# A change to a kernel

A Trainium2 kernel in Tile. Each change is traced through the code before it is run; then its result is given, and at the end why.

## The inputs

From the reference program:

~~~python
D_MODEL = 1024
BATCH = 1
SEQ = 1024
DEPTH = 1
DEC_BATCH = 8
DEC_SEQ = 1
PAST_LEN = 8192
PAGE_SIZE = 128
META = 16
CHUNK = 64
CONV_W = 4
M_HEADS = 4
M_DK = 128
M_DV = 256
G_HEADS = 8
G_DK = 128
G_DV = 128
M_QK = M_HEADS * M_DK
M_V = M_HEADS * M_DV
G_QK = G_HEADS * G_DK
G_V = G_HEADS * G_DV
D_MIX = M_V + G_V
CONV_CH = 2 * G_QK + G_V
IN_SIZES = (M_QK, M_QK, M_V, M_V, M_V, M_HEADS, M_HEADS, G_QK, G_QK, G_V, G_V, G_HEADS, G_HEADS)
IN_COLS = sum(IN_SIZES)
IN_SPLITS = tuple(int(s) for s in np.cumsum(IN_SIZES)[:-1])
EPS = 1e-6
kernel_name = "hymba_mlstm_gdn_decoder_step"
_drawn_inputs = setup_inputs
def setup_inputs(seed: int = 0) -> dict:
    key = jax.random.key(seed)
    ks = jax.random.split(key, 20)
    nrm = jax.random.normal
    dt = jnp.exp(jax.random.uniform(ks[17], (DEPTH, G_HEADS), minval=np.log(1e-3), maxval=np.log(1e-1)))
    return {
        "x_prompt": nrm(ks[0], (BATCH, SEQ, D_MODEL), jnp.float32),
        "x_sample": nrm(ks[1], (DEC_BATCH, DEC_SEQ, D_MODEL), jnp.float32),
        "state_mlstm_C": 0.1 * nrm(ks[2], (DEPTH, DEC_BATCH, M_HEADS, M_DK, M_DV), jnp.float32),
        "state_mlstm_n": 0.5 * nrm(ks[3], (DEPTH, DEC_BATCH, M_HEADS, M_DK), jnp.float32),
        "state_mlstm_m": 0.5 * nrm(ks[4], (DEPTH, DEC_BATCH, M_HEADS), jnp.float32),
        "state_gdn_S": 0.1 * nrm(ks[5], (DEPTH, DEC_BATCH, G_HEADS, G_DK, G_DV), jnp.float32),
        "state_gdn_conv": nrm(ks[6], (DEPTH, DEC_BATCH, CONV_W - 1, CONV_CH), jnp.float32),
        "meta_tokens": nrm(ks[7], (META, D_MODEL), jnp.float32),
        "norm_w": 1.0 + 0.05 * nrm(ks[8], (DEPTH, D_MODEL), jnp.float32),
        "w_in": nrm(ks[9], (DEPTH, D_MODEL, IN_COLS), jnp.float32) * D_MODEL ** -0.5,
        "b_igate": -2.0 + 0.1 * nrm(ks[10], (DEPTH, M_HEADS), jnp.float32),
        "b_fgate": 3.0 + 0.5 * nrm(ks[11], (DEPTH, M_HEADS), jnp.float32),
        "w_mlstm_norm": 1.0 + 0.05 * nrm(ks[12], (DEPTH, M_V), jnp.float32),
        "conv_w": nrm(ks[13], (DEPTH, CONV_W, CONV_CH), jnp.float32) * CONV_W ** -0.5,
        "a_log": jnp.log(jax.random.uniform(ks[14], (DEPTH, G_HEADS), minval=1.0, maxval=16.0)),
        "dt_bias": dt + jnp.log(-jnp.expm1(-dt)),
        "w_gdn_norm": 1.0 + 0.05 * nrm(ks[15], (DEPTH, G_DV), jnp.float32),
        "w_out": nrm(ks[16], (DEPTH, D_MIX, D_MODEL), jnp.float32) * D_MIX ** -0.5,
        "final_norm_w": 1.0 + 0.05 * nrm(ks[18], (D_MODEL,), jnp.float32),
    }
def setup_inputs(seed=0):
    import zlib
    import numpy as np
    out = dict(_drawn_inputs(seed))
    spreads = {}
    factors = {'w_mlstm_norm': 5.292, 'w_gdn_norm': 2.735}
    for name, (base, spread) in spreads.items():
        noise = np.random.default_rng([zlib.crc32(name.encode()), seed]).standard_normal(out[name].shape)
        drawn = base * np.exp(spread * noise) if base else spread * noise
        out[name] = __import__('jax').numpy.asarray(drawn.astype(out[name].dtype))
    for name, factor in factors.items():
        out[name] = (out[name] * factor).astype(out[name].dtype)
    return out
~~~

## The kernel

This version passes the check below. Parts that the changes do not touch are left out, as marked.

~~~python
from bisect import bisect_right
from contextlib import ExitStack
import numpy as np
import concourse.bacc as bacc
import concourse.bass as bass
import concourse.tile as tile
from concourse import mybir
from concourse._compat import with_exitstack
from concourse.bass_utils import run_bass_kernel_spmd
F32 = mybir.dt.float32
F32R = mybir.dt.float32r
I32 = mybir.dt.int32
AF = mybir.ActivationFunctionType
ALU = mybir.AluOpType
PSUM = bass.MemoryType.PSUM
DRAM = bass.MemoryType.DRAM
P = 128
D = 1024
KT = D // P
META = 16
SEQ = 1024
NS = 8
TP = META + SEQ
NT = TP + NS
MH, GH = 4, 8
NCH = 1 + SEQ // P
EPS = 1e-6
BIG = 1e30
MDK = 128.0
BLOCKS_ALL = [(0, 350), (350, 350), (700, 348)]
BLOCKS_Q = [(META - 4, 346), (META + 342, 346), (META + 688, 344)]
BLOCKS_FIRST = [(0, 272), (272, 258), (530, 260), (790, 258)]
BLOCKS_GATE = [(16, 344), (360, 344), (704, 344)]
QM, KM, VM, OM, ZM, IM, FM = 0, 512, 1024, 2048, 3072, 4096, 4100
QG, KG, VG, ZG, BG, AG = 4104, 5128, 6152, 7176, 8200, 8208
WSPLIT = [slice(0, 3), slice(3, 6), slice(6, 8)]
class Engine:
    def __init__(self, plan, name, eng):
        self._plan, self._name, self._eng = plan, name, eng
    def __getattr__(self, op):
        f = getattr(self._eng, op)
        def call(*args, **kw):
            r = f(*args, **kw)
            extra = kw.pop("accum_out", None)
            aps = [x for x in (*args, *kw.values()) if hasattr(x, "tensor")]
            self._plan.note(self._name, op, aps[0], aps[1:], extra, kw.get("op") == ALU.pow)
            return r
        return call
class Plan:
    LAT, SLACK, DMA, POOL, QUEUED = 0.2, 1.0, 2.5, 1.0, 8
    SELF = dict(pe=0.0, dve=0.127, act=0.142, pool=0.102)
    def __init__(self):
        self.clock = dict.fromkeys(("pe", "dve", "act", "pool", "sp", "gen", "dma"), 0.0)
        self.done, self.place, self.read = {}, {}, {}
        self.psum, self.last = set(), {}
        self.ports, self.tiled = ([], []), False
        self.banks, self.dmas = {}, [0.0] * self.QUEUED
        self.threads, self.parts, self.old, self.war = [], {}, {}, set()
    def key(self, x):
        name = x.tensor.name
        if name not in self.parts:
            return name
        pitch, size = self.parts[name]
        return name, x.offset % pitch // size
    def split(self, t, size, old=None):
        pitch = t.ap[0][0] if old is not None else 1 << 40
        self.parts[t.tensor.name] = pitch, size
        if old:
            for i in range(pitch // size + 1):
                self.read[t.tensor.name, i] = self.read.get(old, 0.0)
    def note(self, eng, op, out, ins, extra, power):
        def free(x):
            return int(np.prod(x.shape[1:]))
# ... lines 74 to 137 left out
    def shares(self, op, out, ins):
        if any(self.key(x) in self.psum for x in (*ins, out)):
            return False
        return sum(int(np.prod(x.shape[1:])) > 1 for x in ins) > 1 or op in ("tensor_copy", "tensor_scalar", "memset")
    def when(self, x, wait):
        t, e = self.done.get(self.key(x), (0.0, ""))
        return t + (self.DMA if e == "dma" else wait + self.POOL * (e == "pool"))
    def take(self, tag, bufs, t):
        names, name = self.banks.setdefault(tag, [""] * bufs), self.key(t)
        self.psum.add(name)
        self.last[name] = self.last.get(names[-bufs], (0.0, ""))
        names.append(name)
    def room(self, tag, bufs):
        names = self.banks.get(tag)
        return self.last.get(names[-bufs], (0.0, ""))[0] + self.LAT if names else 0.0
    def add(self, gen, wait=0.45):
        self.threads.append([gen, 0.0, wait])
    def at(self, t):
        x = t[1]
        if callable(x):
            if not x():
                return None
            t[1] = x = 0.0
        return self.clock[x] - self.SLACK if isinstance(x, str) else x
    def step(self, t):
        try:
            x = next(t[0])
        except StopIteration:
            return False
        if isinstance(x, tuple):
            t[1] = self.done.get(self.key(x[0]), (0.0, ""))[0] + x[1]
        else:
            t[1] = 0.0 if x is None else x if callable(x) or isinstance(x, (str, float)) else self.when(x, t[2])
        return True
    @staticmethod
    def run_of(x):
        n = 1
        for stride, k in reversed(x.ap[1:]):
            if stride != n:
                break
            n *= k
        return n
    def run(self, filler):
        fill = [filler, 0.0, self.LAT]
        while fill or self.threads:
            now, first = self.clock["pe"], None
            for t in self.threads + ([fill] if fill else []):
                at = self.at(t)
                if at is not None and (first is None or at < first[0]):
                    first = at, t
                    if at <= now:
                        break
            assert first, "no thread can go on"
            at, t = first
            self.clock["pe"] = max(now, at)
            if not self.step(t):
                if t is fill:
                    fill = None
                else:
                    self.threads.remove(t)
class Ring:
    def __init__(self, plan, make, bufs):
        self.plan, self.make, self.idle, self.names = plan, make, list(range(bufs)), {}
    def can(self, k=1):
        return len(self.idle) >= k
    def get(self, *args):
        i = self.idle.pop(0)
        t, read = self.make(i, *args), self.plan.read
        self.old, self.names[i] = self.names.get(i), t.tensor.name
        read[t.tensor.name] = self.plan.old[t.tensor.name] = read.get(self.old, 0.0) + self.plan.LAT
        return i, t
    def free(self, i):
        self.idle.append(i)
SCRATCH = 1024
GRAIN = 4
LOADW = 0.3
ISPLIT = (8, 10, 12)
RISE = (4, 6, 3)
MERGE = 0.5
SAMPLE = 1.5
ZS = (1, 2, 2, 0, 1, 1, 0, 1)
def weight_tiles():
    t = []
    for h in range(GH):
        t += [QG + P * h, KG + P * h, VG + P * h]
    for h in range(MH):
        t += [QM + P * h, KM + P * h, VM + 2 * P * h, VM + 2 * P * h + P]
    t += [ZG + P * h for h in range(GH)]
    for j in range(2 * MH):
        t += [OM + P * j, ZM + P * j]
    return t
def chunk(c):
    return (0, META) if c == 0 else (META + P * (c - 1), P)
@with_exitstack
def hymba_kernel(ctx: ExitStack, tc: tile.TileContext, a: dict, o: dict):
# ... lines 233 to 238 left out
    cp = ctx.enter_context(tc.tile_pool(name="cp", bufs=1))
    dr = ctx.enter_context(tc.tile_pool(name="dr", bufs=1, space=DRAM))
    ps = ctx.enter_context(tc.tile_pool(name="ps", bufs=4, space=PSUM))
    BANKS = dict(pj=2, s=4, k=2)
    def bank(tag, name):
        t = ps.tile([P, 512], F32, tag=tag, name=name, bufs=BANKS[tag])
        plan.take(tag, BANKS[tag], t)
        return t
    def room(tag):
        return plan.room(tag, BANKS[tag])
    def pst(name):
        return bank("s", name)
    def pst2(name):
        return bank("k", name)
    ident = cp.tile([P, P], F32, name="ident")
    cst = cp.tile([P, 3, P], F32, name="cst")
    triu, mneg, sel = (cst[:, i, :] for i in range(3))
    prm = cp.tile([P, 120], F32, name="prm")
    nw, wmn, wgn, gbias, cw = prm[:, 0:8], prm[:, 8:16], prm[:, 16:17], prm[:, 17:18], prm[:, 18:114]
    m16, neg16 = prm[:, 114:115], prm[:, 115:116]
    ones = cp.tile([P, P], F32, name="ones")
    mhalf = cp.tile([P, 8], F32, name="mhalf")
    pool.memset(mhalf, -0.5)
    phalf = cp.tile([P, NCH], F32, name="phalf")
    alog = cp.tile([P, GH], F32, name="alog")
    xp = ctx.enter_context(tc.tile_pool(name="xp", bufs=1))
    xht = xp.tile([P, 32 * 264], F32R, tag="xh", name="xht")
    xlt = xp.tile([P, 32 * 264], F32R, tag="xl", name="xlt")
    xh, xl = (t[:, 0 : KT * NT].rearrange("p (k t) -> p k t", k=KT) for t in (xht, xlt))
    wp = ctx.enter_context(tc.tile_pool(name="wp", bufs=2))
    wrs = []
    def load_w(src, name, wr=None):
        if wr is None:
            wr = wp.tile([P, KT, P], F32, tag="wr", name=f"wr{name}")
            plan.read[wr.tensor.name] = plan.read.get(wrs[-2], 0.0) if len(wrs) > 1 else 0.0
            wrs.append(wr.tensor.name)
        sp.dma_start(wr, src)
        hl = []
        def split(ks, part, eng=dve):
            if not hl:
                hl.extend(wp.tile([P, KT, P], F32R, tag=f"w{i}", name=f"w{i}{name}") for i in "hl")
            wh, wl = hl
            if part == 0:
                act.copy(wh[:, ks], wr[:, ks])
            else:
                eng.tensor_tensor(out=wl[:, ks], in0=wr[:, ks], in1=wh[:, ks].bitcast(F32), op=ALU.subtract)
        return hl, split, wr
    def product(pt, n, wh, wl, xs, start=True, stop=True, apart=False):
        kinds = [(wh, 0), (wh, 1)] + ([] if wl is None else [(wl, 0)])
        terms = [(kk, *kind) for kind in kinds for kk in range(KT)] if apart else [(kk, *kind) for kk in range(KT) for kind in kinds]
        for k, (kk, w_, i) in enumerate(terms):
            pe.matmul(pt[:, 0:n], w_[:, kk, :], xs(kk)[i], start=start and k == 0, stop=stop and k == len(terms) - 1)
            if k % GRAIN == GRAIN - 1:
                yield None
    def project(name, block, b, hl, evac, need=None, end=None, apart=False):
        (c0, n), (wh, wl) = block, hl
        ks = [i for i in range(NCH) if chunk(i)[0] < c0 + n and sum(chunk(i)) > c0]
        yield lambda: all(("xc", i) in done for i in ks)
        yield max(xdone[i] for i in ks)
        yield lambda: pjs[0] - pjs[1] < 2
        yield room("pj")
        pt = bank("pj", f"pj{name}_{b}")
        pjs[0] += 1
        yield from product(pt, n, wh, wl, lambda kk: (xh[:, kk, c0 : c0 + n], xl[:, kk, c0 : c0 + n]), apart=apart)
        evacq.append((need, lambda: evac(pt, c0, n), end))
        flush()
    pjs, evacq = [0, 0], []
    def ready():
        return bool(evacq) and (evacq[0][0] is None or evacq[0][0]())
    def flush():
        while ready():
            need, evac, end = evacq.pop(0)
            pjs[1] += 1
            evac()
            if end:
                end()
    def late_evacs():
        while not (("x",) in done and not evacq):
            yield lambda: ready() or ("x",) in done and not evacq
            flush()
    def project_all(jobs, hls):
        evacs = []
        for b, block in enumerate(jobs[0]["blocks"]):
            for i, it in enumerate(jobs):
                if b == 0:
                    yield has("split") if len(jobs) > 1 and i else None
                    if hls[i][1] is not None:
                        yield hls[i][1]
                    if it["cond"]:
                        yield it["cond"]
                    evacs.append(it["evac"]())
                last = b == len(it["blocks"]) - 1
                yield from project(it["name"], block, b, hls[i], evacs[i], it.get("need"), it["end"] if last else None, len(jobs) > 1 and b == 0)
    gp = ctx.enter_context(tc.tile_pool(name="gp", bufs=1))
    rows_d = dr.tile([2, 12 * NCH, P], F32, name="rows_d")
    sgate_d = dr.tile([NS, 28], F32, name="sgate_d")
    ngc = gp.tile([P, NCH, GH], F32, name="ngc")
    egc = gp.tile([P, NCH, GH], F32, name="egc")
    negc = gp.tile([P, NCH, GH], F32, name="negc")
    ews = gp.tile([P, NCH, GH], F32, name="ews")
    egend = gp.tile([P, NCH, GH], F32, name="egend")
    bq = gp.tile([P, NCH + 1, GH], F32, name="bq")
    cc = gp.tile([P, NCH, MH], F32, name="cc")
    mt = gp.tile([P, MH, NCH + 1], F32, name="mt")
    dec = gp.tile([P, NCH, MH], F32, name="dec")
    ws = gp.tile([P, NCH, MH], F32, name="ws")
    em = gp.tile([P, NCH, MH], F32, name="em")
    sgb = gp.tile([P, NS, 28], F32, name="sgb")
    wk = ctx.enter_context(tc.tile_pool(name="wk", bufs=2))
    ebuf = []
    for i in range(2):
        ebuf.append(gp.tile([P, 8, P], F32, name=f"ebuf{i}"))
    db = gp.tile([P, 8, P], F32, name="db")
    wa = gp.tile([P, 4, P], F32, name="wa")
    wb = gp.tile([P, 4, P], F32, name="wb")
    hst = gp.tile([P, GH + MH, 8], F32, name="hst")
    usam = gp.tile([P, 24, NS], F32, name="usam")
    pcv = gp.tile([P, 24, 3], F32, name="pcv")
    h_d = dr.tile([GH + 2 * MH, P, 8, P], F32, name="h_d")
    hs = gp.tile([P, 16, NS], F32, name="hs")
    def w(tag, shape, name, bufs=2):
        return wk.tile([P] + shape, F32, tag=tag, name=name, bufs=bufs)
    def ring(tag, bufs):
        tags = [f"{tag}{i}" for i in range(bufs)] + ["B", "E"]
        return Ring(plan, lambda i, shape, name, dt=F32: wk.tile([P] + shape, dt, tag=tags[i], name=name, bufs=1), bufs)
    r_cr = ring("cr", 6)
    r_kq, r_v, r_gm, r_N = ring("kq", 3), ring("v", 4), ring("gm", 3), ring("N", 2)
    done = set()
    def has(*key):
        return lambda: key in done
    junk0, xjunk = (e.rearrange("p a b -> p (a b)") for e in (ebuf[1], ebuf[0]))
    xs, xdone = [], {}
# ... lines 371 to 373 left out
    nrow = wk.tile([1, D], F32, tag="tmp", name="nrow", bufs=1)
    wgr = wp.tile([P, KT, P], F32, tag="wr", name="wrg")
    wgh_ = wk.tile([P, KT, P], F32R, tag="B", name="whg", bufs=1)
    wrs.append(wgr.tensor.name)
    n0 = META + NS
    dve.memset(ones, 1.0)
    act.dma_start(nrow, a["norm_w"].unsqueeze(0))
    sp.dma_start(xs[1][2], a["x_p"][0:P, :])
    act.dma_start(xs[0][2][0:META], a["meta"])
    act.dma_start(xs[0][2][META:n0], a["x_s"])
    act.dma_start(ident, a["cst"][:, 0])
    sp.dma_start(xs[2][2], a["x_p"][P : 2 * P, :])
    act.activation(warm[:, 0:1], mhalf[:, 0:1], AF.Tanh)
    sp.dma_start(prm, a["prm"])
    sp.dma_start(wgr, a["w_gate"])
# ... lines 389 to 398 left out
    def x_sum(i, eng):
        n, xt = n0 if i == 0 else P, xs[i][2]
        ss = w("xss", [2], f"xss{i}", NCH + 1)
        if eng is dve:
            dve.scalar_tensor_tensor(
                out=xjunk[0:n], in0=xt[0:n], scalar=1.0 / D, in1=xt[0:n], op0=ALU.mult, op1=ALU.mult, accum_out=ss[0:n, 0:1])
        else:
            act.activation(junk0[0:n], xt[0:n], AF.Square, scale=D ** -0.5, accum_out=ss[0:n, 0:1])
        pool.tensor_scalar(ss[0:n, 0:1], ss[0:n, 0:1], EPS, None, op0=ALU.add)
        pool.tensor_tensor(out=ss[0:n, 1:2], in0=ss[0:n, 0:1], in1=mhalf[0:n, 0:1], op=ALU.pow)
        return ss
    def x_norm(i, ss):
        xt = xs[i][2]
        ends = []
        for j in range(2):
            half = slice(512 * j, 512 * j + 512)
            dve.scalar_tensor_tensor(out=xt[:, half], in0=xt[:, half], scalar=ss[:, 1:2], in1=nwb[j], op0=ALU.mult, op1=ALU.mult)
            ends.append(plan.done[xt.tensor.name][0] + 0.3)
        return ends
    def x_turn(i, j):
        xt = xs[i][2]
        pt = pst(f"xtp{i}_{j}").rearrange("p (k t) -> p k t", k=4)
        for k in range(4):
            kk = 4 * j + k
            pe.transpose(pt[:, k, :], xt[:, P * kk : P * kk + P], ident)
        return pt
    def x_low(dst, src):
        dve.tensor_tensor(out=xl[dst], in0=src, in1=xh[dst].bitcast(F32), op=ALU.subtract)
        plan.done.pop(xl.tensor.name)
        plan.done.pop(xh.tensor.name, None)
    def place(i, j):
        return slice(None), slice(4 * j, 4 * j + 4), slice(chunk(i)[0], chunk(i)[0] + P)
    def turning(pt, n):
        for _ in range(n):
            pe.matmul(pt[:, 0:P], ones, ones, start=True, stop=True)
    def x_first():
# ... lines 435 to 442 left out
        pt = {(1, j): x_turn(1, j) for j in range(2)}
        act.activation(x0, x0, AF.Copy, scale=ss[0][0:n0, 1:2])
        turning(rise, RISE[2])
        p0 = pst("xtp0")[:, 0 : KT * n0].rearrange("p (k t) -> p k t", k=KT)
# ... lines 447 to 449 left out
        act.copy(wgs[0][:, :, :, 0], wgs[1][:, :, :, 0])
        pool.tensor_tensor(out=wgs[0][:, :, :, 1], in0=wgs[1][:, :, :, 1], in1=wgs[0][:, :, :, 0].bitcast(F32), op=ALU.subtract)
        for j in range(2):
            act.copy(xh[place(1, j)], pt[1, j])
            x_low(place(1, j), pt[1, j])
        t0 = junk0[:, 0 : KT * n0].rearrange("p (k t) -> p k t", k=KT)
        dve.tensor_tensor(out=t0, in0=p0, in1=nw.unsqueeze(2).to_broadcast([P, KT, n0]), op=ALU.mult)
        turning(rise, RISE[2])
        parts = [((slice(None), slice(None), slice(d0, d0 + s1 - s0)), t0[:, :, s0:s1]) for s0, s1, d0 in ((0, META, 0), (META, n0, TP))]
        for j in range(2):
            pt[2, j] = x_turn(2, j)
# ... lines 461 to 502 left out
    def settings():
        pool.memset(phalf, 0.5)
        yield has("xc", 8)
        dve.tensor_scalar(wgh, wgn, 0.5, None, op0=ALU.mult)
        dve.tensor_scalar(wmq, wmn, 0.25, None, op0=ALU.mult)
        yield lambda: all(("xc", i) in done for i in range(NCH))
        for e in (ebuf[0], ebuf[1], db, wa, wb):
            pool.memset(e, 0.0)
            yield "pool"
        for e in vas:
            pool.memset(e[:, 256:257], 1.0)
    gr = wk.tile([P, NT], F32, tag="E", name="gr", bufs=1)
    gi, gbig = r_kq.get([2 * TP], "gb")
    goff = [0]
    def gtile(name, shape, n=P):
        size = int(np.prod(shape))
        ap = gbig[0:n, goff[0] : goff[0] + size]
        goff[0] += size
        if len(shape) == 2:
            ap = ap.rearrange("p (a b) -> p a b", a=shape[0])
        elif len(shape) == 3:
            ap = ap.rearrange("p (a b c) -> p a b c", a=shape[0], b=shape[1])
        return ap
    def evac_gate(pt, c0, n):
        act.activation(gr[:, c0 : c0 + n], pt[:, 0:n], AF.Identity, bias=gbias)
    gate_job = dict(src=a["w_gate"], name="g", blocks=BLOCKS_FIRST, cond=None, evac=lambda: evac_gate, end=lambda: done.add(("gr",)))
    def gates():
        G = gtile("G", [NCH + 1, 4, 8])
# ... lines 531 to 544 left out
        NG = NCH + 1
        yield gbig
        dve.tensor_scalar(G[:, :, 1, :], G[:, :, 1, :], -1.0, None, op0=ALU.mult)
        X = G[:, :, 1::2, :]
# ... lines 549 to 558 left out
        act.activation(e1, e1, AF.Exp, scale=-1.0)
# ... lines 560 to 570 left out
        GL = gtile("GL", [NG, 12])
# ... lines 572 to 580 left out
        C = gtile("C", [NCH, 16])
# ... lines 582 to 586 left out
        R = gtile("R", [12, NCH])
# ... lines 588 to 595 left out
        RR = gtile("RR", [2, P])
# ... lines 597 to 613 left out
        EB = gtile("EB", [NCH, 16])
# ... lines 615 to 633 left out
        ML = gtile("ML", [NCH, MH])
# ... lines 635 to 647 left out
        act.activation(em, tm, AF.Exp, scale=-1.0)
# ... lines 649 to 674 left out
    convs, tails = [], []
# ... lines 676 to 692 left out
    def conv(j, ci, cr, d, m, end):
        yield cr
        for t in range(3):
            yield "dve"
            c_ = cw[:, 4 * j + t : 4 * j + t + 1]
            dve.scalar_tensor_tensor(out=d, in0=cr[:, t : t + m], scalar=c_, in1=d, op0=ALU.mult, op1=ALU.add)
        tails.append(conv_tail(ci, cr, d, m, end))
    def conv_tail(ci, cr, d, m, end):
        th = cr[:, 0:m]
        yield d
        yield "act"
        act.activation(th, d, AF.Tanh, scale=0.5)
        yield cr
        yield "dve"
        dve.scalar_tensor_tensor(out=d, in0=th, scalar=1.0, in1=d, op0=ALU.add, op1=ALU.mult)
        r_cr.free(ci)
        if end:
            end()
    def in_turn(queue):
        for _ in range(3 * 3 * GH + 2 * (len(BLOCKS_FIRST) - len(BLOCKS_ALL))):
            yield lambda: queue
            yield from queue.pop(0)
    def gdn_jobs(h):
        tiles = []
        def dst(part):
            if not tiles:
                tiles.extend([r_kq.get([2, TP], f"kq{h}"), r_v.get([TP], f"v{h}")])
            (ki, kq), (vi, v) = tiles
            hd[h, "P"] = kq, v, ki, vi
            return (kq[:, 1, :], kq[:, 0, :], v)[part]
# ... lines 723 to 728 left out
    def decay(gm, h):
        sp.dma_start(gm, rows_d[0, NCH * h : NCH * h + NCH].partition_broadcast(P))
        for c0, c1 in ((0, 3), (3, 6), (6, 9)):
            yield gm
            g_, sh = gm[:, c0:c1], [P, c1 - c0, P]
            yield "dve"
            dve.tensor_tensor(out=g_, in0=g_, in1=mneg.unsqueeze(1).to_broadcast(sh), op=ALU.add)
            for c in range(c0, c1):
                yield gm
                yield "act"
                act.activation(gm[:, c], gm[:, c], AF.Exp, bias=ngc[:, c, h : h + 1])
    hd = {}
    def gdn_decay(h):
        yield lambda: ("rows",) in done and r_gm.can()
        gi, gm = r_gm.get([NCH, P], f"gm{h}")
        yield from decay(gm, h)
        hd[h] = dict(gm=gm, gi=gi)
        done.add(("gm", h))
    def gdn_prep(h):
# ... lines 748 to 756 left out
        for c4 in (0, 1, 5):
# ... lines 758 to 764 left out
            for c in range(c4, c + 1):
                T = chunk(c)[1]
# ... lines 767 to 776 left out
            for c in range(c4, c + 1):
                T = chunk(c)[1]
# ... lines 779 to 784 left out
        nd = dr.tile([4 * 8 + 1, 32, 32], F32, tag="nd", name=f"nd{h}", bufs=2)
        ed = dr.tile([4 * 8 + 1, 32, 32], F32, tag="ed", name=f"ed{h}", bufs=2)
# ... lines 787 to 792 left out
    def gdn_inverse(h):
# ... lines 794 to 796 left out
        B = wk.tile([nb, 32, 32], F32, tag="B", name=f"B{h}", bufs=1)
        E = wk.tile([nb, 32, 32], F32, tag="E", name=f"E{h}", bufs=1)
        tmp = wk.tile([nb, 256], F32, tag="tmp", name=f"tmp{h}", bufs=1)
# ... lines 800 to 811 left out
    def gdn_merge(h):
# ... lines 813 to 817 left out
        em0 = wk.tile([32, 32], F32, tag="em0", name=f"em0{h}")
# ... lines 819 to 827 left out
        def halves(name, lhs, rhs):
            pt = pst2(f"{name}{h}")
            for i in (0, 4, 1, 5, 2, 6, 3, 7):
                half, j = divmod(i, 4)
                pe.matmul(pt[64 * half : 64 * half + 64, 64 * j : 64 * j + 64], lhs[:, i], rhs[:, i], start=True, stop=True)
            return [pt[64 * half : 64 * half + 64, 0 : 2 * P].rearrange("p (a b) -> p a b", a=4) for half in range(2)]
        def pairs(name, lhs, ls, rhs, rs, row):
            pt = pst2(f"{name}{h}")
            for i in range(8):
                for k in range(2):
                    r0 = 64 * k + row
                    pe.matmul(pt[r0 : r0 + 32, 32 * i : 32 * i + 32], lhs[:, i, ls(k)], rhs[:, i, rs(k)], start=True, stop=True)
            return [(slice(64 * k + row, 64 * k + row + 32), pt[64 * k + row : 64 * k + row + 32, 0 : 2 * P].rearrange("p (a b) -> p a b", a=8)) for k in range(2)]
        def at(k):
            return slice(32 * k, 32 * k + 32)
        def first(k):
            return at(2 * k)
        def second(k):
            return at(2 * k + 1)
# ... lines 847 to 861 left out
        for half in range(2):
# ... lines 863 to 867 left out
        for half in range(2):
# ... lines 869 to 872 left out
    def gdn_chain(h):
# ... lines 874 to 900 left out
        S = None
        yield pre[0][1]
        for c in range(NCH):
# ... lines 904 to 907 left out
            R = vt
            if c > 0:
                pe.matmul(sk[:, P : 2 * P], kc, S, start=True, stop=True)
                pe.matmul(tp[:, 3 * P : 4 * P], qc, S, start=True, stop=True)
                R = w("R", [P], f"R{h}_{c}")
# ... lines 913 to 939 left out
            S = Sn
# ... lines 941 to 949 left out
        done.add(("C", h))
    def rsqrt_wide(y, x, t):
        dve.tensor_scalar(y.bitcast(I32), x.bitcast(I32), -0.5, float(0x5F3759DF), op0=ALU.mult, op1=ALU.add)
        for _ in range(3):
            dve.tensor_tensor(out=t, in0=y, in1=y, op=ALU.mult)
            dve.tensor_tensor(out=t, in0=t, in1=x, op=ALU.mult)
            dve.tensor_scalar(t, t, -0.5, 1.5, op0=ALU.mult, op1=ALU.add)
            dve.tensor_tensor(out=y, in0=y, in1=t, op=ALU.mult)
    def gdn_sample():
# ... lines 959 to 971 left out
        def tap(t):
            return cwv[:, :, t : t + 1].to_broadcast([P, 24, NS])
# ... lines 974 to 1004 left out
        vb_d = dr.tile([64, P], F32, name="vb_d")
# ... lines 1006 to 1008 left out
        for h in range(GH):
# ... lines 1010 to 1025 left out
            def of(i):
                c = 256 + 16 * (h - h0) + 8 * i
                return at[:, c : c + 33 * NS - 32 : 33]
# ... lines 1029 to 1038 left out
            vsb = wk.tile([NS, P], F32, tag="vsb", name=f"vsb{h}")
# ... lines 1040 to 1059 left out
    msam = gp.tile([P, 4, MH, NS], F32, name="msam")
    def mlstm_jobs(h):
        tiles = []
        def dst(part):
            if not tiles:
                tiles.append(r_kq.get([2, TP], f"mkq{h}"))
            if part > 1:
                tiles.append(r_v.get([TP], f"mv{h}_{part}"))
                return tiles[-1][1]
            hd["m", h] = tiles
            return tiles[0][1][:, 1 - part, :]
        def evac_(part):
            d = dst(part)
            sc = MDK ** -0.5 if part == 1 else 1.0
            def evac(pt, c0, n):
                m = min(c0 + n, TP) - c0
                act.activation(d[:, c0 : c0 + m], pt[:, 0:m], AF.Copy, scale=sc)
                if m < n:
                    act.activation(msam[:, part, h, :], pt[:, m:n], AF.Copy, scale=sc)
            return evac
# ... lines 1080 to 1085 left out
    vas = [gp.tile([P, 258], F32, name=f"va{i}") for i in range(2)]
    def mlstm_chain(h):
# ... lines 1088 to 1135 left out
        for c in range(NCH):
            T = chunk(c)[1]
# ... lines 1138 to 1161 left out
                def norm(st=st, ho=ho, c=c):
                    dve.tensor_scalar(st[:, 2:3], ho[:, 256:257], -1.0, em[:, c, h : h + 1], op0=ALU.mult, op1=ALU.max)
                    dve.tensor_scalar(st[:, 0:1], ho[:, 256:257], st[:, 2:3], None, op0=ALU.max)
                    dve.tensor_tensor(out=st[:, 2:3], in0=st[:, 0:1], in1=st[:, 0:1], op=ALU.mult)
                    dve.scalar_tensor_tensor(
                        out=hst[:, h, c - 1 : c], in0=st[:, 2:3], scalar=EPS, in1=st[:, 1:2], op0=ALU.mult, op1=ALU.add)
# ... lines 1168 to 1184 left out
    def mlstm_sample():
# ... lines 1186 to 1213 left out
        vb_d = dr.tile([MH, 2, NS, P], F32, name="mvb_d")
# ... lines 1215 to 1217 left out
        for h in range(MH):
            for i in range(2):
# ... lines 1220 to 1222 left out
                vsb = wk.tile([NS, P], F32, tag="vsb", name=f"mvsb{h}_{i}")
                act.copy(vsb, vp[0:NS, 0:P])
                sp.dma_start(vb_d[h, i], vsb)
            for i in range(2):
# ... lines 1227 to 1243 left out
                yield vb
                pool.tensor_tensor(out=vb, in0=vb, in1=kw[:, h].unsqueeze(2).to_broadcast([P, NS, P]), op=ALU.mult)
                dve.tensor_tensor(out=num[:, i, h], in0=qc, in1=decb[:, h], op=ALU.mult)
                dve.tensor_tensor(out=t[:, 7, h], in0=t[:, 2, h], in1=msam[:, 2 + i, h], op=ALU.mult)
                dve.tensor_tensor(out=num[:, i, h], in0=num[:, i, h], in1=t[:, 7, h], op=ALU.add)
                dve.tensor_tensor(out=s_, in0=s_, in1=decb[:, h].unsqueeze(2).to_broadcast([P, NS, P]), op=ALU.mult)
                yield vb
                dve.tensor_tensor(out=s_, in0=s_, in1=vb, op=ALU.add)
# ... lines 1252 to 1258 left out
        dve.scalar_tensor_tensor(
            out=t[:, 4], in0=ms[:, 0:32].rearrange("p (h b) -> p h b", h=MH), scalar=1.0 / 256, in1=t[:, 4], op0=ALU.mult, op1=ALU.add)
        rsqrt_wide(t[:, 12], t[:, 4], t[:, 13])
        for i in range(2):
            dve.tensor_tensor(out=hs[:, i : 8 : 2, :], in0=num[:, i], in1=t[:, 12], op=ALU.mult)
        done.add(("samples",))
    NO = SEQ + NS
    HALF = SEQ // 2
    gs = gp.tile([P, 16, NS], F32, name="gs")
    ys = gp.tile([P, 20, NS], F32, name="ys")
    wgh = gp.tile([P, 1], F32, name="wgh")
    wmq = gp.tile([P, 8], F32, name="wmq")
    y_d = dr.tile([GH, P, SEQ], F32, name="y_d")
    s_d = dr.tile([GH, P, HALF], F32, name="s_d")
    c_d = dr.tile([GH, P, 5, HALF], F32, name="c_d")
    for t, size in ((y_d, P * SEQ), (s_d, P * HALF), (c_d, 5 * P * HALF)):
        plan.split(t, size)
    slots = {}
    def slot(k):
        if k not in slots:
            r, n = (r_kq, 2) if k < 6 else (r_N, 1)
            _, t = r.get([n, 2, HALF], f"left{k}", F32R)
            plan.split(t, HALF, r.old)
            plan.war.add(t.tensor.name)
            for i in range(n):
                slots[k + i] = t[:, i, 0], t[:, i, 1]
        return slots[k]
    def gate(kt_, wcol):
        j = kt_ % 8
        if kt_ >= 8:
            yield lambda: ("mP", MH - 1) in done and ("C", j) in done and ("z", j) in done and (j in slots or (r_kq if j < 6 else r_N).can()) and r_gm.can(2)
            gi, y = r_gm.get([SEQ], f"y{kt_}")
        else:
            yield lambda: ("mC", j // 2) in done and ("y", 8 + j) in done and (j < 2 or ("y", j - 2) in done) and r_gm.can()
        hi, ht = r_gm.get([8, P], f"ht{kt_}")
        yield max(plan.read[ht.tensor.name], plan.read[y.tensor.name] if kt_ >= 8 else 0.0)
        if kt_ >= 8:
            sp.dma_start(y, g_d[j])
        sp.dma_start(ht, h_d[kt_])
        hh = kt_ // 2 if kt_ < 8 else kt_ - 4
        rs = w("rs", [8], f"rs{kt_}")
        pool.tensor_tensor(out=rs, in0=hst[:, hh, :], in1=mhalf, op=ALU.pow)
        yield ht
        pool.tensor_tensor(out=ht, in0=ht, in1=rs.unsqueeze(2).to_broadcast([P, 8, P]), op=ALU.mult)
        yield ht
        if kt_ < 8:
            yield has("zm", j)
            gi, y = hd["mg", j]
        yield y
        if kt_ < 8:
            pool.tensor_scalar(gs[:, j, :], y[:, SEQ:NO], wcol, None, op0=ALU.mult)
        for half in (slice(0, HALF), slice(HALF, SEQ)):
            pt = pst(f"hT{kt_}_{half.start}")
            for c in range(4):
                pe.transpose(pt[:, P * c : P * c + P], ht[:, half.start // P + c, :], ident)
            dve.scalar_tensor_tensor(out=y[:, half], in0=pt, scalar=wcol, in1=y[:, half], op0=ALU.mult, op1=ALU.mult)
        u = ht.rearrange("p c t -> p (c t)")
        yield y
        if kt_ >= 8:
            sp.dma_start(y_d[j], y)
            high, low = slot(j)
            act.copy(high, y[:, 0:HALF])
            pool.tensor_tensor(out=u[:, 0:HALF], in0=y[:, HALF:SEQ], in1=y[:, 0:HALF], op=ALU.subtract)
            yield high
            dve.tensor_tensor(out=low, in0=y[:, 0:HALF], in1=high.bitcast(F32), op=ALU.subtract)
            r_gm.free(gi)
            yield u
            sp.dma_start(s_d[j], u[:, 0:HALF])
            r_gm.free(hi)
        else:
            sp.dma_start(c_d[j, :, 0], y[:, HALF:SEQ])
            yield r_gm.can
            yi, g = r_gm.get([SEQ], f"yg{j}")
            yield plan.read[g.tensor.name]
            sp.dma_start(g, y_d[j])
            yield g
            pool.tensor_tensor(out=u, in0=y[:, 0:SEQ], in1=g, op=ALU.add)
            pool.tensor_tensor(out=g[:, 0:HALF], in0=g[:, 0:HALF], in1=y[:, HALF:SEQ], op=ALU.add)
            pool.tensor_tensor(out=g[:, HALF:SEQ], in0=y[:, 0:HALF], in1=y[:, HALF:SEQ], op=ALU.subtract)
            r_v.free(gi)
            yield g
            sp.dma_start(c_d[j, :, 1:3], u.rearrange("p (a t) -> p a t", a=2))
            r_gm.free(hi)
            sp.dma_start(c_d[j, :, 3:5], g.rearrange("p (a t) -> p a t", a=2))
            r_gm.free(yi)
        done.add(("y", kt_))
    def silu_evac(name, g, to=None):
        def evac(pt, c0, n):
            d = slice(c0 - META, c0 - META + n)
            ti, th = r_cr.get([354], f"th{name}_{c0}")
            r_cr.free(ti)
            act.activation(th[:, 0:n], pt[:, 0:n], AF.Tanh, scale=0.5)
            dve.scalar_tensor_tensor(out=g[:, d], in0=th[:, 0:n], scalar=1.0, in1=pt[:, 0:n], op0=ALU.add, op1=ALU.mult)
            if to is not None:
                dve.scalar_tensor_tensor(out=g[:, d], in0=to[:, d], scalar=1.0, in1=g[:, d], op0=ALU.add, op1=ALU.mult)
        return evac
    g_d = dr.tile([GH, P, SEQ], F32, name="g_d")
    def z_job(h):
        def store(i, g, d):
            yield g
            if d.stop == NO:
                act.activation(gs[:, 8 + h, :], g[:, SEQ - d.start :], AF.Copy, scale=wgh)
                d = slice(d.start, SEQ)
                done.add(("z", h))
            sp.dma_start(g_d[h][:, d], g[:, 0 : d.stop - d.start])
            r_cr.free(i)
        def evac(pt, c0, n):
            i, g = r_cr.get([354], f"z{h}_{c0}")
            g = g[:, 0:n]
            act.activation(g, pt[:, 0:n], AF.Tanh, scale=0.5)
            dve.scalar_tensor_tensor(out=g, in0=g, scalar=1.0, in1=pt[:, 0:n], op0=ALU.add, op1=ALU.mult)
            plan.add(store(i, g, slice(c0 - META, c0 - META + n)))
        return dict(
            src=a["wt"][40 + h], name=f"z{h}", blocks=BLOCKS_GATE, need=r_cr.can, cond=None, evac=lambda: evac, end=None)
    def gdn_gates():
        for h in range(GH):
            yield from gate(8 + h, wgh)
    def gate_jobs():
        def tile_(key, name):
            hd[key] = r_v.get([NO], name)
            return hd[key][1]
        for j in range(2 * MH):
            def evac_o(j=j):
                to = tile_(("to", j), f"to{j}")
                plan.add(gate(j, wmq[:, j : j + 1]))
                def evac(pt, c0, n):
                    d = slice(c0 - META, c0 - META + n)
                    act.activation(to[:, d], pt[:, 0:n], AF.Tanh, scale=0.5)
                return evac
            def end_z(j=j):
                r_v.free(hd["to", j][0])
                done.add(("zm", j))
# ... lines 1391 to 1394 left out
    ADD, SUB = ALU.add, ALU.subtract
    PRODUCTS = (
# ... lines 1397 to 1404 left out
    LEFT = (None, (s_d, None), (c_d, 0), (c_d, 2), (c_d, 3), (c_d, 1), (c_d, 4))
    NP, NI = len(PRODUCTS), 4
# ... lines 1407 to 1409 left out
    DEEP = 3
    def places():
        yield has("samples")
        for e in ebuf:
            yield e.rearrange("p a b -> p (a b)")
        for i in range(2):
            yield has("split", i)
            t = wp.tile([P, 2 * HALF], F32, tag="wr", name=f"wout{i}")
            plan.read[t.tensor.name] = plan.read.get(wrs[-2], 0.0)
            wrs.append(t.tensor.name)
            yield t
        yield has("x")
        for tag, old in (("xh", xht), ("xl", xlt)):
            t = xp.tile([P, 32 * 264], F32, tag=tag, name=f"region{tag}")
# ... lines 1424 to 1427 left out
        yield from region[0:12]
    def weight_loads():
        where = places()
        for q in [((r, 1), i) for i in range(NI) for r in range(2)] + [((r, 0), i) for r in range(2) for i in range(NI)]:
            for t in where:
                if hasattr(t, "tensor"):
                    break
                yield t
            (r, c), i = q
            if c == 0:
                yield has("used", r, (2 - r) * i)
            raw[q] = t.rearrange("p (k c) -> p k c", k=2)
            sp.dma_start(raw[q], a["wo"][r, c, i])
            if len(raw) % 2 == 0:
                yield None
        done.add(("raw",))
    def pair(n):
        if n < DEEP:
            pairs.append([wp.tile([P, D], F32R, tag=f"w{i}", name=f"ow{i}{n}") if n < 2 else r_v.get([D], f"ow{i}{n}", F32R)[1] for i in "hl"])
            plan.war.update(t.tensor.name for t in pairs[n])
        return [t.rearrange("p (k c) -> p k c", k=2) for t in pairs[n % DEEP]]
    def right_sums():
        n, users = 0, []
        for p, ((b1, b2, op), _) in enumerate(PRODUCTS):
            for i in range(NI):
                yield lambda: (b1, i) in raw and (b2 is None or (b2, i) in raw)
                if b2 is None:
                    sources[n] = raw[b1, i]
                else:
                    yield raw[b1, i]
                    yield raw[b2, i]
                    yield lambda: n < 1 or users[-1 if n < 2 else -2] in right
                    if n == 2:
                        yield has("region")
                    t = fwb if n < 2 else region[12 + len(users) % 2]
                    src = t.rearrange("p (k c) -> p k c", k=2)
                    pool.tensor_tensor(out=src, in0=raw[b1, i], in1=raw[b2, i], op=op)
                    sources[n] = src
                    users.append(n)
                n += 1
    def right_splits():
        for n in range(NP * NI):
            yield lambda: n in sources
            yield has("item", n - (2 if n < 2 else DEEP))
            if n == 2:
                yield has("x")
                yield lambda: r_v.can(2)
            yield sources[n]
            wh, wl = pair(n)
            for k in range(2):
                act.copy(wh[:, k], sources[n][:, k])
            for k in range(2):
                dve.tensor_tensor(out=wl[:, k], in0=sources[n][:, k], in1=wh[:, k].bitcast(F32), op=ALU.subtract)
            right[n] = wh, wl
    def left_loads():
        for p in range(1, NP):
            t, c = LEFT[p]
            for k in range(8):
                yield lambda: ("used", p - 1, k) in done and (p == 1 or ("y", k) in done)
                sp.dma_start(slots[k][1].bitcast(F32), t[k] if c is None else t[k, :, c])
                done.add(("left", p, k))
    def left_splits():
        for p in range(1, NP):
            for k in range(8):
                yield has("left", p, k)
                high, low = slots[k]
                yield low
                yield "act"
                act.copy(high, low.bitcast(F32))
                yield high
                yield "dve"
                dve.tensor_tensor(out=low, in0=low.bitcast(F32), in1=high.bitcast(F32), op=ALU.subtract)
                done.add(("parts", p, k))
# ... lines 1501 to 1568 left out
    stats = {}
    def residual():
        yield has("region")
        for n, (c, t) in enumerate([(c, t) for t in range(4) for c in range(2)]):
            if c == 0:
                yield has("used", 0, 4 + t)
            if n == 0:
                x_ = region[14]
            else:
                r = r_v if n < 3 else r_gm
                yield lambda: len(pairs) == DEEP and r.can() and (n < 3 or ("y", 7) in done)
                _, x_ = r.get([D], f"xr{c}_{t}")
            q0 = HALF * c + P * t
            sp.dma_start(x_, a["x_p"][q0 : q0 + P, :])
            xr[c, t] = x_
        xs_ = region[15][0:NS]
        sp.dma_start(xs_, a["x_s"])
        xr["s"] = xs_
        yield has("product", 3)
        sp.dma_start(fwb, a["final_w"].partition_broadcast(P))
        done.add(("fw",))
    def sample_rows():
        yield has("samples")
        yield lambda: all(("y", k) in done for k in range(16))
        dve.memset(ys, 0.0)
        dve.tensor_tensor(out=ys[:, 0:16], in0=hs, in1=gs, op=ALU.mult)
        yield has("used", 2, 3)
        yield lambda: "s" in xr and ("drain", 1, 3) in done
        for q in list(raw):
            yield raw[q]
        yf, x_ = ys.rearrange("p k b -> p (k b)"), xr["s"]
        for h in range(2):
            yield room("s")
            pt = pst(f"ops{h}")
            for k in range(16):
                j = k % 4
                pe.matmul(
                    pt[32 * j : 32 * j + 32], yf[:, 8 * k : 8 * k + 32], raw[(k < 8, h), k % 8 // 2][:, k % 2],
                    start=k < 4, stop=k >= 12)
            yield pt
            for j in range(4):
                part = x_[:, HALF * h : HALF * h + HALF]
                dve.tensor_tensor(out=part, in0=part, in1=pt[32 * j : 32 * j + NS], op=ADD)
        done.add(("ops",))
        st = w("fst", [4], "fsts", 9)[0:NS]
        yield x_
        for h in range(2):
            act.activation(junk[0:NS], x_[:, HALF * h : HALF * h + HALF], AF.Square, accum_out=st[:, h : h + 1])
        yield st
        dve.tensor_scalar(st[:, 0:1], st[:, 0:1], EPS * D, None, op0=ADD)
        yield st
        dve.tensor_scalar(st[:, 2:3], st[:, 1:2], st[:, 0:1], 1.0 / D, op0=ADD, op1=ALU.mult)
        pool.tensor_tensor(out=st[:, 3:4], in0=st[:, 2:3], in1=mhalf[0:NS, 0:1], op=ALU.pow)
        yield st
        dve.scalar_tensor_tensor(out=x_, in0=x_, scalar=st[:, 3:4], in1=fwb[0:NS], op0=ALU.mult, op1=ALU.mult)
        sp.dma_start(o["y_s"], x_)
    def filler():
        gdn, z = [list(gdn_jobs(h)) for h in range(GH)], [z_job(h) for h in range(GH)]
        jobs = [gate_job]
        for h, n in enumerate(ZS):
            jobs += gdn[h]
            jobs += [z.pop(0) for _ in range(n)]
        jobs += [j for h in range(MH) for j in mlstm_jobs(h)] + z + list(gate_jobs())
        nj = len(jobs)
        loaded, whole, pieces = [], {}, [0]
        def loads(force=False):
            def split(j):
                if j not in whole or force or j == 0:
                    return j in whole
                low = loaded[j][0][1].tensor.name
                return pieces[0] >= whole[j] + 2 and plan.clock["pe"] >= plan.done[low][0] + LOADW
            while len(loaded) < nj and split(max(len(loaded) - 2, 2)):
                it = jobs[len(loaded)]
                loaded.append(load_w(it["src"], it["name"]))
        loaded.extend([((wgh_, None), None, wgr), *wfirst])
        whole[0] = -9
        def first():
            yield has("split")
            whole[1] = whole[2] = -9
            loads()
        plan.add(first())
        for i, it in enumerate(jobs):
            hl, after, splits = loaded[i][0], i + 1, ISPLIT
            if i in (1, 2):
                continue
            if i == 0:
                prod, after, splits = project_all(jobs[0:3], [x[0] for x in loaded[0:3]]), 3, (56, 58, 60)
            else:
                prod = project_all([it], [hl])
            p = -1
            for x in prod:
                if x is not None:
                    yield x
                    continue
                p += 1
                pieces[0] += 1
                loads()
                if after < nj:
                    for k in range(3):
                        for part in range(2):
                            if p - part != splits[k]:
                                continue
                            if after >= len(loaded):
                                yield lambda: loads(True) or after < len(loaded)
                            loaded[after][1](WSPLIT[k], part)
                            if k == 2 and part == 1:
                                whole[after] = pieces[0]
                                if after >= nj - 2:
                                    done.add(("split", after - nj + 2))
                yield None
            if i >= nj - 2:
                done.add(("item", i - nj))
        done.add(("x",))
        yield from out_products()
    def chains():
        for h in range(GH):
            yield from gdn_chain(h)
        for h in range(MH):
            yield from mlstm_chain(h)
    def samples():
        yield from gdn_sample()
        yield from mlstm_sample()
    def each(step):
        for h in range(GH):
            yield from step(h)
    plan.add(x_first())
    for i in range(5, NCH):
        plan.add(x_prep(i))
    plan.add(gates())
    plan.add(settings())
    plan.add(chains(), 0.3)
    for t in (late_evacs(), each(gdn_merge), each(gdn_inverse), each(gdn_prep), each(gdn_decay), in_turn(tails), in_turn(convs), gdn_gates(), weight_loads(), right_sums(), right_splits(), left_loads(), left_splits(), residual(), sample_rows()):
        plan.add(t)
    plan.add(samples(), SAMPLE)
    plan.run(filler())
_OUTS = {
    "y_p": (SEQ, D), "y_s": (NS, D), "p_C": (MH, P, 256), "p_n": (P, MH), "p_m": (1, MH), "p_S": (GH, P, P),
    "p_conv": (P, 24, 3), "s_C": (MH, 2, P, NS, P), "s_n": (P, MH, NS), "s_m": (NS, MH), "s_S": (GH, P, NS, P),
    "s_conv": (P, 24, NS, 3),
}
def layouts(inp):
    f = np.float32
    inp = {k: np.asarray(v) for k, v in inp.items()}
    w_in, w_out = inp["w_in"][0], inp["w_out"][0]
    def wtile(c0):
        return w_in[:, c0 : c0 + P].reshape(KT, P, P).transpose(1, 0, 2)
    wg = np.zeros((P, KT, P), f)
# ... lines 1716 to 1745 left out
def assemble(r):
    return (
        r["y_p"][None], r["y_s"][:, None], r["p_C"][None, None], r["p_n"].T[None, None], r["p_m"].reshape(1, 1, MH),
        r["p_S"][None, None], r["p_conv"].transpose(2, 1, 0).reshape(1, 1, 3, 24 * P),
        r["s_C"].transpose(3, 0, 2, 1, 4).reshape(1, NS, MH, P, 256), r["s_n"].transpose(2, 1, 0)[None],
        r["s_m"][None], r["s_S"].transpose(2, 0, 1, 3)[None],
        r["s_conv"].transpose(2, 3, 1, 0).reshape(1, NS, 3, 24 * P),
    )
def build(nc, shapes):
    a = {k: nc.dram_tensor(f"in_{k}", s, F32, kind="ExternalInput").ap() for k, s in shapes.items()}
    o = {k: nc.dram_tensor(f"out_{k}", s, F32, kind="ExternalOutput").ap() for k, s in _OUTS.items()}
    with tile.TileContext(nc, schedule_with_timeline_sim=True) as tc:
        hymba_kernel(tc, a, o)
def kernel(**inputs):
    arrays = layouts(inputs)
    nc = bacc.Bacc("TRN2", target_bir_lowering=False, num_devices=1, dynamic_dma_scratch_size=SCRATCH)
    build(nc, {k: v.shape for k, v in arrays.items()})
    r = run_bass_kernel_spmd(nc, [{f"in_{k}": v for k, v in arrays.items()}], core_ids=[0])
    got = assemble({k: np.asarray(r.results[0][f"out_{k}"]) for k in _OUTS})
    return tuple(np.ascontiguousarray(x) for x in got)
~~~

## The check

Each version is built for the chip and then run in the instruction-level simulator with its race detector on. The run must end, and the outputs must be finite and agree with the reference within bounds. A version can fail by a data race, a semaphore race, a deadlock, NaN or inf, wrong values, a read of memory that it has not written, or a refusal by the build. The simulator fills memory that was never written with NaN and refuses most reads of bytes that still belong to an earlier tile. Tile gives a tile its slot at its first write; tiles of one tag take their slots in the order in which the code first writes them, while other ready work may be reordered; a deadlock over slots is found when the kernel is built.

## Change 1, to the kernel above

~~~diff
--- before.py
+++ after.py
@@ -352,6 +352,8 @@
     wa = gp.tile([P, 4, P], F32, name="wa")
     wb = gp.tile([P, 4, P], F32, name="wb")
     hst = gp.tile([P, GH + MH, 8], F32, name="hst")
+    rsg = gp.tile([P, GH + MH, 8], F32, name="rsg")
+    rst = gp.tile([P, GH, 8], F32, name="rst")
     usam = gp.tile([P, 24, NS], F32, name="usam")
     pcv = gp.tile([P, 24, 3], F32, name="pcv")
     h_d = dr.tile([GH + 2 * MH, P, 8, P], F32, name="h_d")
@@ -1296,17 +1298,17 @@
             sp.dma_start(y, g_d[j])
         sp.dma_start(ht, h_d[kt_])
         hh = kt_ // 2 if kt_ < 8 else kt_ - 4
-        rs = w("rs", [8], f"rs{kt_}")
-        pool.tensor_tensor(out=rs, in0=hst[:, hh, :], in1=mhalf, op=ALU.pow)
+        yield has("rs", hh)
         yield ht
-        pool.tensor_tensor(out=ht, in0=ht, in1=rs.unsqueeze(2).to_broadcast([P, 8, P]), op=ALU.mult)
+        for c in range(8):
+            act.activation(ht[:, c], ht[:, c], AF.Copy, scale=rsg[:, hh, c : c + 1])
         yield ht
         if kt_ < 8:
             yield has("zm", j)
             gi, y = hd["mg", j]
         yield y
         if kt_ < 8:
-            pool.tensor_scalar(gs[:, j, :], y[:, SEQ:NO], wcol, None, op0=ALU.mult)
+            act.activation(gs[:, j, :], y[:, SEQ:NO], AF.Copy, scale=wcol)
         for half in (slice(0, HALF), slice(HALF, SEQ)):
             pt = pst(f"hT{kt_}_{half.start}")
             for c in range(4):
@@ -1318,7 +1320,7 @@
             sp.dma_start(y_d[j], y)
             high, low = slot(j)
             act.copy(high, y[:, 0:HALF])
-            pool.tensor_tensor(out=u[:, 0:HALF], in0=y[:, HALF:SEQ], in1=y[:, 0:HALF], op=ALU.subtract)
+            dve.tensor_tensor(out=u[:, 0:HALF], in0=y[:, HALF:SEQ], in1=y[:, 0:HALF], op=ALU.subtract)
             yield high
             dve.tensor_tensor(out=low, in0=y[:, 0:HALF], in1=high.bitcast(F32), op=ALU.subtract)
             r_gm.free(gi)
@@ -1332,9 +1334,13 @@
             yield plan.read[g.tensor.name]
             sp.dma_start(g, y_d[j])
             yield g
-            pool.tensor_tensor(out=u, in0=y[:, 0:SEQ], in1=g, op=ALU.add)
-            pool.tensor_tensor(out=g[:, 0:HALF], in0=g[:, 0:HALF], in1=y[:, HALF:SEQ], op=ALU.add)
-            pool.tensor_tensor(out=g[:, HALF:SEQ], in0=y[:, 0:HALF], in1=y[:, HALF:SEQ], op=ALU.subtract)
+            for half in (slice(0, HALF), slice(HALF, SEQ)):
+                yield "dve"
+                dve.tensor_tensor(out=u[:, half], in0=y[:, half], in1=g[:, half], op=ALU.add)
+            yield "dve"
+            dve.tensor_tensor(out=g[:, 0:HALF], in0=g[:, 0:HALF], in1=y[:, HALF:SEQ], op=ALU.add)
+            yield "dve"
+            dve.tensor_tensor(out=g[:, HALF:SEQ], in0=y[:, 0:HALF], in1=y[:, HALF:SEQ], op=ALU.subtract)
             r_v.free(gi)
             yield g
             sp.dma_start(c_d[j, :, 1:3], u.rearrange("p (a t) -> p a t", a=2))
@@ -1370,6 +1376,15 @@
             plan.add(store(i, g, slice(c0 - META, c0 - META + n)))
         return dict(
             src=a["wt"][40 + h], name=f"z{h}", blocks=BLOCKS_GATE, need=r_cr.can, cond=None, evac=lambda: evac, end=None)
+    def head_norms():
+        for heads in ([("C", h) for h in range(GH)], *([("mC", h)] for h in range(MH))):
+            yield lambda: all(k in done for k in heads)
+            h0 = heads[0][1] if len(heads) == 1 else MH
+            n = slice(h0, h0 + len(heads))
+            yield hst
+            rsqrt_wide(rsg[:, n], hst[:, n], rst[:, 0 : len(heads)])
+            for i in range(len(heads)):
+                done.add(("rs", h0 + i))
     def gdn_gates():
         for h in range(GH):
             yield from gate(8 + h, wgh)
@@ -1697,7 +1712,7 @@
     plan.add(gates())
     plan.add(settings())
     plan.add(chains(), 0.3)
-    for t in (late_evacs(), each(gdn_merge), each(gdn_inverse), each(gdn_prep), each(gdn_decay), in_turn(tails), in_turn(convs), gdn_gates(), weight_loads(), right_sums(), right_splits(), left_loads(), left_splits(), residual(), sample_rows()):
+    for t in (late_evacs(), each(gdn_merge), each(gdn_inverse), each(gdn_prep), each(gdn_decay), in_turn(tails), in_turn(convs), head_norms(), gdn_gates(), weight_loads(), right_sums(), right_splits(), left_loads(), left_splits(), residual(), sample_rows()):
         plan.add(t)
     plan.add(samples(), SAMPLE)
     plan.run(filler())
~~~

### Trace

1. The hunks, in order.
 - New SBUF tiles `rsg` [P, 12, 8] (384 bytes per partition) and `rst` [P, 8, 8] (256 bytes), in pool `gp`.
 - `gate`: tile `rs` (tag "rs") and its `pool` power go. `yield has("rs", hh)` comes in, and the broadcast multiply on `ht` becomes eight `act` copies scaled by columns of `rsg`. The `gs` scaling moves from `pool` to `act`.
 - `gate`, `kt_ >= 8`: the half difference into `u` moves from `pool` to `dve`.
 - `gate`, `kt_ < 8`: three `pool` sums become four `dve` instructions with `yield "dve"` before each.
 - New generator `head_norms`, writing `rsg` and `rst` from `hst`.
 - `head_norms()` joins the thread list before `gdn_gates()`.

2. Space: the growth is 640 bytes less the two 32-byte "rs" buffers, 576 bytes before any padding. Several tiles sit in omitted lines (`xs`, the chain and sample tiles), so no total can be formed. The growth is small and nothing is concluded from it.

3. Does `head_norms` index the rows that `gate` reads? The first trip has `heads` with eight keys, so `h0 = MH` = 4 and `n = slice(4, 12)`; it records ("rs", 4) to ("rs", 11). The next has [("mC", 0)], so `h0` = 0, `n = slice(0, 1)`, and it records ("rs", 0). The last has [("mC", 3)], `n = slice(3, 4)`, ("rs", 3).
 `hh = kt_ // 2 if kt_ < 8 else kt_ - 4`: `kt_` 8 gives 4, 15 gives 11, 0 and 1 give 0, 7 gives 3. All twelve rows are produced and every key asked for is recorded.

4. Is all of `hst` in those rows written first? The mLSTM writer is printed: `out=hst[:, h, c - 1 : c]`, and with `NCH` = 9 the chunks 1 to 8 cover columns 0 to 7. It sits in a deferred `norm`, whose calls are left out, as is the line adding ("mC", h). The old gate read the same row after `("mC", j // 2) in done`, but it also waited for `("y", 8 + j)`, so its read could come later.
 For j = 0 that extra wait could hide a late write. However `h_d[kt_]` and the row were both taken by the old gate as complete at ("mC", h), as far as its explicit conditions go; the extra key concerns `y_d`.
 For GDN, `done.add(("C", h))` is printed as the last line of `gdn_chain`, after its loop. The old gate additionally waited for ("mP", 3). The GDN `hst` writes are in omitted lines; the printed lines show no writer outside the chains. No fault appears, with a residue of doubt on the unseen lines.

5. Does the changed emission order expose a read before a write on the chip? `rsqrt_wide` is issued after those keys, and Tile orders its reads of `hst` behind writers already issued. mLSTM writes issued afterwards touch rows 0 to 3, while the first call reads rows 4 to 11. Even a coarser dependency would only add a backward edge. `rsg` is written by the `dve` calls before `done.add(("rs", ...))`, and only then does a gate issue its `act` reads. `rst` is reused over five calls, with the first instruction in each iteration, `out=t, in0=y, in1=y`, overwriting it before reading; the reuse is ordered by Tile.

6. Is the arithmetic equal to the power -0.5? The first line forms bits -0.5·x + 0x5F3759DF through `I32` views. The product and sum pass through fp32 on VectorE, which the Trainium skill says is exact for integers only below 2^24, so the seed loses low bits; near 1.6e9 the spacing is 128, a relative disturbance around 1e-5 of the mantissa. Three steps y·(1.5 − 0.5·x·y²) follow. An error of 3.4% becomes about 0.17%, then about 5e-6, then the fp32 floor. The input must be positive and normal: the mLSTM value has a squared maximum with `em` times `EPS` plus `st[:, 1:2]`, and the old power needed a positive value too. Values differ only at rounding level.

7. Shapes and engines. `rsg[:, 4:12]`, `hst[:, 4:12]` and `rst[:, 0:8]` are all [P, 8, 8]; the single-head case is [P, 1, 8] for each. All are fp32 at partition 0 in SBUF, so the `I32` views keep element size and alignment, and two-input `dve` operations start in one quadrant. `rsg[:, hh, c : c + 1]` is a [P, 1] fp32 scale, which the skill's ScalarE page allows as a pointer operand. Copy is a filler function in every table set. `ht[:, c]` is [P, 128] in place; eight columns cover all of `ht`, so the transposes later read only scaled data.
 `gs[:, j, :]` and `y[:, SEQ:NO]` are both [P, 8]; `wcol` is `wmq[:, j : j + 1]`, written in `settings`.

8. The split sums: can a half be overwritten early? `u[:, 0:512]` = y + g and `u[:, 512:1024]` = y + g use the original g. Only then does `g[:, 0:HALF]` take g + y's right half, and last `g[:, HALF:SEQ]` takes the difference, needing only y. The old sequence was the same order, so the four results are identical. Has `u` lost live contents? The transposes of `ht` were issued before, and the writes wait for those reads. In the other branch `u[:, 0:HALF]` is written after both transposes too.

9. Do the new yields let a ring slot go early? During `yield "dve"`, `gi`, `hi` and `yi` are all still held. `r_v.free(gi)` follows the final read of y; `r_gm.free(hi)` follows the store of `u`; `r_gm.free(yi)` follows the store of `g`. In the GDN branch `r_gm.free(gi)` comes after every use of y is issued. A next owner's first write is therefore later in the code than all these accesses. That answers both the stale-tile and the slot-deadlock question.

10. Can the threads stop? A gate holding `r_gm` slots waits for ("rs", hh). `head_norms` takes no ring slot: it needs only the chain keys. GDN gates start after ("C", j) and ("mP", 3), and `gdn_chain` runs for all heads ahead of `mlstm_chain` in `chains`, so all C keys come. Could the chains need a slot a waiting gate holds? At GDN gate entry ("mP", 3) is in, and all eight C keys must come before any mLSTM chain starts. `gdn_decay` takes `r_gm` for heads whose decay precedes their C; if a gate for head 0 held two slots before head 7's decay, it would stick, but ("mP", 3) means the mLSTM projections. The jobs of mLSTM follow all GDN jobs, though this key's setter is unseen. The mLSTM heads get their key immediately after ("mC", h), in order 0 to 3, which is the gate order. No printed cycle exists.

11. `yield hst`, tile yields and "dve" are forms handled by `step` and `at`; the list comprehension with the starred generator is valid Python, and the lambda reads `heads` during its own trip.

12. Weighing: no printed line yields a fault. The riskiest new access is the early batch read of `hst[:, 4:12]`, covered by all eight ("C", h) keys, each set on the last line of `gdn_chain`. Next come the moved slot holdings in step 10 and the unformed space total. The forecast is that the version passes.

Verdict before the run: it passes the check (chance of passing: 86 in 100).

### Result

The version passed the check.

## Why change 1 passed

A near version deadlocked:

~~~text
DeadlockException: Deadlock detected!
Tile su_8706 (needed by I-8707, InstTensorTensor from kernel.py::43) is waiting for a slot of tag 'sx' of pool 'wk' (bufs=1); all of that tag's slots are held by srs_271.
Tile pjm1_2_1_8770 (needed by I-8771, InstMatmult from kernel.py::43) is waiting for a slot of tag 'pj' of pool 'ps' (bufs=2); all of that tag's slots are held by pjm1_1_2_8697, pjm1_2_0_8744.
If the tiles on a line above must be live at the same time, raise bufs= for their tag or give some of them another tag.
  line 1777, in kernel: build(nc, {k: v.shape for k, v in arrays.items()})
  line 1772, in build: with tile.TileContext(nc, schedule_with_timeline_sim=True) as tc:
~~~

From that version to this one:

~~~diff
--- before.py
+++ after.py
@@ -354,4 +354,5 @@
     hst = gp.tile([P, GH + MH, 8], F32, name="hst")
     rsg = gp.tile([P, GH + MH, 8], F32, name="rsg")
+    rst = gp.tile([P, GH, 8], F32, name="rst")
     usam = gp.tile([P, 24, NS], F32, name="usam")
     pcv = gp.tile([P, 24, 3], F32, name="pcv")
@@ -1377,5 +1378,4 @@
             src=a["wt"][40 + h], name=f"z{h}", blocks=BLOCKS_GATE, need=r_cr.can, cond=None, evac=lambda: evac, end=None)
     def head_norms():
-        t = w("sx", [3, 24, NS], "srs", bufs=1)[:, 0, 0:GH]
         for heads in ([("C", h) for h in range(GH)], *([("mC", h)] for h in range(MH))):
             yield lambda: all(k in done for k in heads)
@@ -1383,5 +1383,5 @@
             n = slice(h0, h0 + len(heads))
             yield hst
-            rsqrt_wide(rsg[:, n], hst[:, n], t[:, 0 : len(heads)])
+            rsqrt_wide(rsg[:, n], hst[:, n], rst[:, 0 : len(heads)])
             for i in range(len(heads)):
                 done.add(("rs", h0 + i))
~~~

The place that could most easily break is the scratch of `rsqrt_wide`. `head_norms` calls it five times: once after all eight ("C", h) keys, then once after each ("mC", h). Taken as one tile, the scratch stays live from the first call to the last, though no value passes from one call to the next.

`rst = gp.tile([P, GH, 8], F32, name="rst")` keeps this right. It is a tile of its own in `gp`, under its own name, so no printed later tile needs its slot.

The near version instead took `w("sx", [3, 24, NS], "srs", bufs=1)` once, before the loop. Its first write comes in the first call and its last use after ("mC", 3). The message shows `su_8706` waiting for the one 'sx' slot, held by `srs_271`. `pjm1_2_1_8770` also waits, because both 'pj' slots are held by `pjm1_1_2_8697` and `pjm1_2_0_8744`.

Likely `su` was written, in code order, between the first and last calls, so the slot would be freed only by work behind the blocked instructions. The lines that write `su` are left out, so the exact chain from 'sx' to 'pj' is not printed.

The deciding rule is from the message: a tag with bufs=1 holds one live tile. The near version gave no program; no chip run is shown.

The trace in hindsight. The forecast was right. No step that the verdict rests on is false, but "it would stick" in step 10 does not follow from the printed lines: `ring("gm", 3)` has three slots, so a gate that holds two leaves one for `gdn_decay`. Steps 5 and 10 come nearest to deciding it: `rst` is overwritten before it is read, and `head_norms` "takes no ring slot". The trace places `rst` in `gp` but never asks whether scratch living over five calls shares a tag, which is the near version's fault; step 12 ranks the `hst` read first instead. The pass settles the space doubt of step 2 and the slot doubt of step 10 and, for the simulator, the `hst` doubt of step 4. Steps 4 and 10 rested partly on left-out lines.

To carry over. Under `tc.manual_schedule()`, when a generator keeps one scratch tile of a tag with bufs=1 across waits on other threads, check that no other tile of its tag is first written between its first and last use; else raise bufs= or give it a tag of its own.
